# A change to a kernel

A Trainium2 kernel in raw Bass. Each change is traced through the code before it is run; then its result is given, and at the end why.

## The inputs

From the reference program:

~~~python
D_MODEL = 1024
BATCH = 1
SEQ = 1024
DEPTH = 1
DEC_BATCH = 8
DEC_SEQ = 1
PAST_LEN = 4096
PAGE_SIZE = 128
GLA_HEADS = 4
GLA_DK = 64
GLA_DV = 128
GLA_GATE_RANK = 16
GLA_GATE_TEMP = 16.0
GLA_CHUNK = 64
NSA_HEADS = 8
NSA_KV_HEADS = 2
NSA_GROUP = NSA_HEADS // NSA_KV_HEADS
NSA_HEAD_DIM = 64
CMP_LEN = 32
CMP_STRIDE = 16
CMP_HIDDEN = 128
SEL_BLOCK = 64
SEL_TOPK = 16
WINDOW = 512
NSA_QBLK = 64
D_FF = 4 * D_MODEL
EPS = 1e-6
NEG_SCORE = -1e9
FORCE_SCORE = 1e9
GLA_QK_W = GLA_HEADS * GLA_DK
GLA_V_W = GLA_HEADS * GLA_DV
NSA_Q_W = NSA_HEADS * NSA_HEAD_DIM
NSA_KV_W = NSA_KV_HEADS * NSA_HEAD_DIM
MIX_WIDTH = GLA_V_W + NSA_Q_W
IN_SIZES = (GLA_QK_W, GLA_QK_W, GLA_V_W, GLA_V_W, GLA_GATE_RANK, NSA_Q_W, 6 * NSA_KV_W, 3 * NSA_HEADS)
IN_WIDTH = 2 * GLA_QK_W + 2 * GLA_V_W + GLA_GATE_RANK + NSA_Q_W + 6 * NSA_KV_W + 3 * NSA_HEADS
kernel_name = 'hymba_gla_nsa_sandwich_decoder_step'
~~~

The reference program's inputs, by name, type and shape:

~~~text
x_prompt: float32 [1, 1024, 1024]
x_sample: float32 [8, 1, 1024]
cache_nsa_kv: float32 [1, 320, 128, 4, 2, 64]
state_nsa_win: float32 [1, 8, 512, 2, 2, 64]
state_gla: float32 [1, 8, 4, 64, 128]
page_table: int32 [8, 32]
norm_mix_pre: float32 [1, 1024]
norm_mix_post: float32 [1, 1024]
w_in: float32 [1, 1024, 2856]
w_gla_gate: float32 [1, 16, 256]
b_gla_gate: float32 [1, 256]
gla_norm: float32 [1, 128]
w_cmpk_1: float32 [1, 32, 64, 128]
pe_cmpk: float32 [1, 32, 64]
w_cmpk_2: float32 [1, 128, 64]
w_cmpv_1: float32 [1, 32, 64, 128]
pe_cmpv: float32 [1, 32, 64]
w_cmpv_2: float32 [1, 128, 64]
w_out: float32 [1, 1024, 1024]
norm_ffn_pre: float32 [1, 1024]
norm_ffn_post: float32 [1, 1024]
w_ff_up: float32 [1, 1024, 4096]
w_ff_down: float32 [1, 4096, 1024]
~~~

## The kernel

This version passes the check below. Parts that the changes do not touch are left out, as marked.

~~~python
from contextlib import ExitStack
import concourse.bass as bass
from concourse import mybir
FP32 = mybir.dt.float32
INT32 = mybir.dt.int32
ALU = mybir.AluOpType
ACT = mybir.ActivationFunctionType
AX = mybir.AxisListType
ds = bass.ds
D = 1024
T = 1024
B = 8
N = T + B
P = 128
KD = D // P
CH = N // 3
PAST = 4096
# ... lines 18 to 24 left out
CLEN, CSTR, CHID = 32, 16, 128
# ... lines 26 to 38 left out
NCS = (PAST + 1 - CLEN) // CSTR + 1
# ... lines 40 to 58 left out
def layout(nc, ctx, M):
    def sb(name, shape, dt=FP32):
        return ctx.enter_context(nc.sbuf_tensor(name, shape, dt))
    M.X = sb("X", [P, QT, D])
    M.hT = sb("hT", [P, KD, N])
    M.Zf = sb("Z", [P, 24 * N])
    M.Z = M.Zf[:, :].rearrange("p (a n) -> p a n", n=N)
    M.ring = sb("ring", [P, 4096])
    M.wt = M.ring[:, :].rearrange("p (s k c) -> p s k c", s=2, c=P)
    M.srow = sb("srow", [P, 4128])
    M.misc = sb("misc", [P, 2560])
    M.Xs = M.misc[0:B, 0:D]
    M.rows = M.srow[:, 0:2 * D].rearrange("p (a d) -> p a d", a=2)
    M.norm_steps = 0
    M.dense = None
    M.ident = sb("ident", [P, P])
    M.ones = sb("ones", [P, P])
    M.nw = sb("nw", [P, 2, KD])
    M.eps = sb("eps", [P, 1])
    M.one = sb("one", [P, 1])
    M.gn = sb("gn", [P, 1])
    M.bg = sb("bg", [P, 2])
    M.wg = sb("wg", [RANK, 256])
    M.gt = sb("gt", [P, QT, NGATE])
    M.sg = sb("sg", [B, 3, B])
    M.zs = sb("zs", [P, 22, B])
    M.pn = sb("pn", [1, 2 * H])
    M.pages = M.Z[:, Z_Q, 0:B * NPAGES].bitcast(INT32)
    M.idx = sb("idx", [P, B * 4], mybir.dt.uint32)
    M.pick = sb("pick", [P, 8], mybir.dt.uint32)
    M.PS = ctx.enter_context(nc.psum_tensor("PS", [P, 8, 512], FP32))
    M.wsm = M.Zf[:, 23 * N:23 * N + KD * (RANK + NGATE)].rearrange("p (k c) -> p k c", k=KD)
    M.mid_steps = 0
    M.sems = {}
# ... lines 93 to 96 left out
    M.sem = sem
    M.passing = []
    def sem_of_stage(name):
        M.sems[name] = nc.alloc_semaphore(name=name)
        M.passing.append(name)
        return M.sems[name]
    M.sem_of_stage = sem_of_stage
def end_of_stage(nc, M):
    nc.clear_and_free_semaphores([M.sems.pop(name) for name in M.passing])
    M.passing = []
def phase_load(nc, M, A, block):
# ... lines 108 to 112 left out
    def _(pool):
# ... lines 114 to 116 left out
        pool.memset(M.ident[:, :], 0.0).then_inc(c0, 1)
        pool.wait_ge(c0, 1)
        pool.affine_select(out=M.ident[:, :], in_=M.ident[:, :], compare_op=ALU.not_equal, fill=1.0,
# ... lines 120 to 139 left out
CW = HN // 2
KQ = 4
M1, M2, M6, M5, M7, M3, M4 = range(7)
# ... lines 143 to 155 stand in the diff
        b, NP = self.base, len(self.kinds)
        return dict(prod=b["prod"] + 7 * NP, sums=b["sums"] + 4 * NP,
                    act=b["act"] + sum(len(self.on_act(i)) for i in range(NP)),
# ... lines 159 to 165 stand in the diff
        return tuple(e for e in self.order(n) if self.kinds[n] == "add" or e in ADDED)
    def wait_loaded(self, eng, n):
        eng.wait_ge(self.ready[n % 2], self.base["load"][n % 2] + 16 * sum(self.parts[n % 2:n + 1:2]))
    def wait_sums(self, eng, n, count):
        eng.wait_ge(self.sums_r, self.base["sums"] + 4 * n + count)
# ... lines 171 to 177 left out
    def wait_product(self, eng, n, e):
        eng.wait_ge(self.prod, self.base["prod"] + 7 * n + self.order(n).index(e) + 1)
# ... lines 180 to 183 left out
def bank_of(M, n, e):
    return {M1: 2 * (n % 2), M6: 2 * (n % 2), M7: 2 * (n % 2), M4: 2 * (n % 2), M2: 2 - 2 * (n % 2),
            M5: 6, M3: 6}[e]
# ... lines 187 to 190 left out
    return x.rearrange("p (c n) -> p c n", n=CW)
def weight_sums(nc, pool, st, w, n):
    if n >= 1:
        st.wait_product(pool, n - 1, M5)
    pool.tensor_tensor(st.s1, block(w, 1, 0), block(w, 1, 1), ALU.add).then_inc(st.sums_r, 1)
    st.wait_sums(pool, n, 1)
    pool.tensor_tensor(st.s2, st.s1, block(w, 0, 0), ALU.subtract).then_inc(st.sums_r, 1)
    pool.tensor_tensor(block(w, 1, 0), block(w, 0, 0), block(w, 1, 0), ALU.subtract).then_inc(st.sums_r, 1)
    if n >= 1:
        st.wait_product(pool, n - 1, M3)
    st.wait_sums(pool, n, 2)
    pool.tensor_tensor(st.s4, block(w, 0, 1), st.s2, ALU.subtract).then_inc(st.sums_r, 1)
def seven_products(nc, M, pe, st, n, data, before):
# ... lines 204 to 206 left out
    operands = {M1: (block(w, 0, 0), b11), M2: (block(w, 0, 1), b21), M6: (st.s2, t2), M5: (st.s1, t1),
                M7: (block(w, 1, 0), t3), M3: (st.s4, b22), M4: (block(w, 1, 1), t4)}
    for e in st.order(n):
        a, b = operands[e]
        before(e)
        if e == M1 and n >= 1:
            st.wait_moved(pe, n - 1, M2)
        if e == M2 and n >= 1:
            st.wait_moved(pe, n - 1, M4)
        if e == M6:
            st.wait_moved(pe, n, M1)
            st.wait_sums(pe, n, 2)
        if e == M5 and n >= 1:
            st.wait_moved(pe, n - 1, M3)
            st.wait_sums(pe, n, 1)
        if e == M7:
            st.wait_moved(pe, n, M6)
            st.wait_sums(pe, n, 3)
        if e == M3:
            st.wait_moved(pe, n, M5)
            st.wait_sums(pe, n, 4)
        if e == M4:
            st.wait_moved(pe, n, M7)
        for k in range(KQ):
            for c in range(2):
                last = nc.tensor.matmul(M.PS[:, bank_of(M, n, e) + c, 0:CW], a[:, k, :], b[:, k, c * CW:(c + 1) * CW],
                                        start=e in (M1, M2, M5) and k == 0, stop=k == KQ - 1, skip_group_check=True)
        last.then_inc(st.prod, 1)
def place(tile0, tile1, e):
    tile = tile0 if e in (M1, M2, M6, M3) else tile1
    return tile[:, 0:HN] if e in (M1, M2, M4) else tile[:, HN:N]
class Norm:
    def __init__(self, nc, M, use, front, back, early):
        self.nc, self.M, self.use, self.front, self.back, self.early = nc, M, use, front, back, early
        self.order = (tuple(range(QT + 1)), (5, 6, 7, QT, 4, 0, 1, 2, 3), (0, 1, 2, 3, 7, QT, 6, 5, 4))[use]
# ... lines 242 to 288 left out
    def turn(self, pe, i):
        nc, M, n, t = self.nc, self.M, self.toks(i), self.order[i]
        if self.use == 2:
            M.nested.wait_last(pe, i)
        else:
            last = len(M.dense.kinds) - 1
            if i == 0:
                for e in (M3, M7):
                    M.dense.wait_moved(pe, last, e)
            if t == 0:
                for e in (M2, M4):
# ... lines 300 to 312 left out
        for k in range(KD):
            done = nc.tensor.transpose(M.PS[0:n, b + k // 4, (k % 4) * P:(k % 4 + 1) * P],
                                       M.Z[:, 16 + k, t * P:t * P + n], M.ident[:, :])
# ... lines 316 to 345 left out
def phase_norms(nc, M, A, O, block, norm, feed=None):
    NT, dense, use, front, back = QT + 1, M.dense, norm.use, norm.front, norm.back
    toks, junk, diag, st = norm.toks, norm.junk, norm.diag, norm.st
# ... lines 349 to 354 left out
    def _(sp):
# ... lines 356 to 370 left out
        elif back is not None:
            nest = M.nested
            for s in range(2):
                dense.wait_product(sp, KD // 2 - 2 + s, M4)
# ... lines 375 to 390 left out
    def _(pe):
        def turn_back(i):
# ... lines 393 to 453 left out
    def _(dve):
        def diagonal(i):
# ... lines 456 to 464 left out
            nc.vector.tensor_scalar(diag[0:n, i % 2, 0:n], M.ident[0:n, 0:n], r, None, ALU.mult).then_inc(dgr, 1)
# ... lines 466 to 499 left out
    K.pm, K.c32, K.off, K.ptf = scratch[:, 177:178], scratch[:, 178:179], scratch[:, 179:180], scratch[:, 180:244]
    K.which = M.X[:, 7, 7972 - 7 * D:7980 - 7 * D]
    return K
def gate_seg(M, a, h, n=HN):
# ... lines 504 to 510 left out
def phase_project(nc, M, A, O):
    NP, HT2, S, G4 = 11, T // 2, M.sem, H // KVH
# ... lines 513 to 524 left out
    M.pe = M.misc[:, 192:224].rearrange("p (v j) -> p v j", v=2)
    M.w2 = M.misc[:, 224:352].rearrange("p (v d) -> p v d", v=2)
    M.slope = M.misc[:, 608:616].rearrange("p (k g) -> p k g", k=KVH)
    M.qsc = M.misc[:, 616:620]
    M.nsl = M.misc[:, 620:628].rearrange("p (g k x) -> p g k x", g=G4, k=KVH)
    M.tri = M.misc[:, 628:756]
    M.eg = M.misc[:, 2400:2416].rearrange("p (b a) -> p b a", a=2)
    M.ends = M.misc[:, 2432:2464].rearrange("p (a c) -> p a c", a=2)
    M.state = Xf[:, 0:2048].rearrange("p (b a v) -> p b a v", b=B, a=2)
    M.w1 = M.ring[:, :].rearrange("p (v j f) -> p v j f", v=2, f=CHID)
# ... lines 535 to 539 left out
    st = M.Zf[:, (Z_Q + 2) * N:(Z_Q + 2) * N + 1536].rearrange("p (s c) -> p s c", s=2)
# ... lines 541 to 566 left out
    with nc.Block() as block_:
        @block_.sync
        def _(sp):
            def store(t):
# ... lines 571 to 587 left out
            for n in range(2, NP):
                for t in in_slots(7 * (n - 2), 7 * (n - 1)):
                    store(t)
                st_.wait_product(sp, n - 2, M4)
# ... lines 592 to 617 left out
            st_.wait_product(sp, NP - 2, M4)
            sp.dma_start(M.w1[:, 1, :, :], A["w_cmpv_1"][0].rearrange("(j q) d f -> (q d) j f", q=2)).then_inc(w1_l, 16)
            st_.wait_product(sp, NP - 1, M5)
            sp.dma_start(M.state, A["state_gla"][0].rearrange("b (a q) k v -> (q k) b a v", q=2)).then_inc(st_l, 16)
            st_.wait_product(sp, NP - 1, M4)
# ... lines 623 to 670 left out
        def _(pe):
# ... lines 672 to 693 left out
            def kv_rows(t):
                n = P if t < QT else B
                if t == 0:
                    st_.wait_moved(pe, AT_KV, M4)
                    st_.wait_moved(pe, AT_KV, M3)
                else:
                    pe.wait_ge(*by(t - 1))
                for j in range(6):
                    nc.tensor.transpose(M.PS[0:n, 4 + j // 4, (j % 4) * P:(j % 4 + 1) * P],
                                        M.Z[:, Z_KV + j, t * P:t * P + n], M.ident[:, :]).then_inc(turned, 1)
                if t < QT:
                    nc.tensor.transpose(M.PS[:, 5, 256:256 + 40], M.Z[0:40, Z_SM, t * P:t * P + n],
                                        M.ident[0:40, 0:40]).then_inc(turned, 1)
            small_products()
            for n in range(NP):
                def before(e):
                    if n == 0 and e in (M6, M5, M7, M4):
                        pe.wait_ge(hsum, {M6: 2, M5: 2, M7: 3, M4: 4}[e])
# ... lines 712 to 720 left out
        def _(act):
            def kv_rows(t):
# ... lines 723 to 726 left out
                if s == 0:
# ... lines 728 to 731 left out
                    nc.scalar.activation(st[0:n, s, 512:768], M.PS[0:n, 5, 0:256], ACT.Copy).then_inc(rows[0], 1)
# ... lines 733 to 763 left out
            def sigmoid(h):
                if h >= 2:
                    act.wait_ge(t1r, h - 1)
                if h % 2 == 0:
                    st_.wait_moved(act, AT_R + h // 2, M4)
                    st_.wait_moved(act, AT_R + h // 2, M3)
                nc.scalar.activation(sig[h % 2], M.Z[:, Z_GR + h, :], ACT.Sigmoid).then_inc(sgm, 1)
            for n in range(NP):
                for e in range(7):
                    slot = 7 * n + e
                    if slot == 0:
                        act.wait_ge(small, 1)
                        for h in range(2):
                            nc.scalar.activation(M.Z[0:RANK + NGATE, Z_SM, h * HN:(h + 1) * HN]
                                                 .rearrange("p (c n) -> p c n", n=CW),
                                                 M.PS[64 * h:64 * h + RANK + NGATE, 4 + 2 * h:6 + 2 * h, 0:CW],
                                                 ACT.Copy).then_inc(smv, 1)
# ... lines 781 to 811 left out
                    if n < AT_Q:
                        nc.scalar.activation(out, bank_view(M, n, e), ACT.Copy).then_inc(st_.act, 1)
# ... lines 814 to 818 left out
        def _(dve):
# ... lines 820 to 843 left out
            def decayed_queries():
                st_.wait_moved(dve, 0, M4)
                st_.wait_moved(dve, 0, M3)
# ... lines 847 to 850 left out
            def decayed_keys():
                st_.wait_moved(dve, AT_K, M4)
                st_.wait_moved(dve, AT_K, M3)
# ... lines 854 to 931 left out
            for n in range(NP):
                for e in range(7):
# ... lines 934 to 966 left out
                    st_.wait_moved(dve, n, {M2: M1, M7: M5, M3: M6}[e])
# ... lines 968 to 974 left out
def phase_mid(nc, M, A, O):
    S, K, G4 = M.sem, M.K, H // KVH
# ... lines 977 to 993 left out
    M.hb = M.misc[:, 604:606]
    M.kcT, M.vcp = M.misc[:, 0:NCP], M.misc[:, 64:64 + P]
    hid = M.misc[:, 352:352 + 4 * NCP].rearrange("p (v h n) -> p v h n", v=2, h=2)
    RS, RW, RC = M.srow[:, 0:RSEL], M.srow[:, RSEL:RSEL + RWIN], M.srow[:, RSEL + RWIN:RSEL + RWIN + RCMP]
    DS, OB, X, VT, KT = 0, 2, 4, 6, 7
# ... lines 999 to 1012 left out
    with nc.Block() as block:
# ... lines 1014 to 1071 left out
        def _(pe):
# ... lines 1073 to 1115 left out
            def outputs(t):
# ... lines 1117 to 1135 left out
            def turn_back(t):
# ... lines 1137 to 1195 left out
        def _(act):
            def vk_new():
# ... lines 1198 to 1200 left out
                nc.scalar.activation(kr, M.PS[0:B, KT, 0:256], ACT.Copy).then_inc(vke, 1)
            def vk(t):
# ... lines 1203 to 1206 left out
                if t - 2 in CONV_AT:
# ... lines 1208 to 1210 left out
                    nc.scalar.activation(M.hb[:, v:v + 1], M.PS[:, KT, 256 + 2 * NCP:257 + 2 * NCP], ACT.Copy).then_inc(hbr, 1)
                nc.scalar.activation(kltk[:, t % 2], M.PS[:, KT, 0:256].rearrange("p (a n) -> p a n", n=P), ACT.Copy)\
                  .then_inc(vke, 1)
            def out(t):
# ... lines 1215 to 1217 left out
                nc.scalar.activation(Osb[:, t % 2].rearrange("p (q a) n -> p q (a n)", q=2), M.PS[:, OB:OB + 2, 0:256],
                                     ACT.Copy).then_inc(oev, 1)
# ... lines 1220 to 1254 left out
        def _(dve):
# ... lines 1256 to 1289 left out
            def sums(t):
# ... lines 1291 to 1364 left out
def phase_attend(nc, M, A, O, block):
    PW = T + RWIN + 64
    SEL0, WIN0, CMP0 = 0, T, T + RWIN
    CMP, SEL, WINB = 0, 1, 2
# ... lines 1369 to 1411 left out
    M.all_groups, M.all_units = first_group[NSU], NSU
# ... lines 1413 to 1462 left out
    def _(act):
        def exps(n, g, k):
# ... lines 1465 to 1474 left out
        def move(n, j):
# ... lines 1476 to 1479 left out
            nc.scalar.activation(ptile[gc % 4][0:w, :], M.PS[0:w, 4 + gc % 2, :], ACT.Copy).then_inc(moved[0], 1)
# ... lines 1481 to 1570 left out
    def _(pe):
# ... lines 1572 to 1589 left out
        def turn(n, j):
# ... lines 1591 to 1597 left out
            for kvh in range(KVH):
                for g in range(2):
                    last = nc.tensor.transpose(M.PS[0:w, 4 + gc % 2, (2 * kvh + g) * P:(2 * kvh + g + 1) * P],
                                               p_of(n, g, kvh)[:, c:c + w], M.ident[:, :])
            last.then_inc(turned, 1)
        def values(n, j):
# ... lines 1604 to 1614 left out
        for n in range(-2, NSU):
            J = stages(n)
            for i in range(J):
                for j in pair(n, i):
                    turn(n, j)
                for j in pair(n, i - 1):
                    values(n, j)
# ... lines 1622 to 1624 left out
            for j in pair(n, J - 1):
                values(n, j)
def phase_sample(nc, M, A, O, block_, norm):
    K, S = M.K, M.sem
    NG, NS, NPAIR, R, NT4 = 8, 4, B // 2, 16, 8
    EVENS, NODD = 128, NCS // 2
    Zf, Xf = M.Zf, M.X[:, :, :].rearrange("p a n -> p (a n)")
    Xq = Xf.rearrange("p (q x) -> p q x", x=HD)
    X, st_mix = M.mix, M.mix.st
# ... lines 1634 to 1640 left out
    hid = M.srow[:, 512:512 + 4 * NCS].rearrange("p (v h n) -> p v h n", v=2, h=2)
# ... lines 1642 to 1644 left out
    kcT, kwT = Zf[:, 23728:23728 + NCS], Zf[:, 23984:24496]
    tab2 = Zf[0:R, 24496:24756].rearrange("p (a j) -> p a j", a=NPAIR)
    tab1, pint, pflt = Zf[0:R, 22112:22177], Zf[0:R, 22180:22308].bitcast(INT32), Zf[0:R, 22308:22436]
    marks, places, pages_of = Zf[0:R, 22436:22501], Zf[0:R, 22504:22520], Zf[0:R, 22520:22536]
    tags, spread = Zf[0:R, 22536:22552], Zf[0:R, 22552:22616].rearrange("p (c s) -> p c s", c=4)
# ... lines 1650 to 1652 left out
    pcT = M.misc[:, 64:96].rearrange("p (n x) -> p n x", n=2)
    Sw = [M.misc[:, 352:481], M.misc[:, 606:735]]
    pc = M.misc[0:R, K.spare:K.spare + 256]
    imp = M.misc[0:R, K.spare + 256:K.spare + 256 + NSELS]
    st = M.misc[:, K.spare + 322:2560]
    mm, neg, lsum, w2c, selb = st[:, 4:6], st[:, 6:8], st[:, 8:10], st[:, 10:12], st[:, 72:80]
    ynew = st[:, 110:238].rearrange("p (g x) -> p g x", g=4)
    cmax, cneg, csum, crec, top, Mx = st[0:R, 28:29], st[0:R, 29:30], st[0:R, 30:31], st[0:R, 31:32], st[0:R, 32:40], st[0:2, 40:72]
    win = A["state_nsa_win"][0].rearrange("b (c p) w h d -> b w p c (h d)", p=P)
    def tail(p, at, n, rows=P):
        base = 18496 if p < NPAIR - 1 else 0
# ... lines 1664 to 1696 left out
    epe, eact, edve = S("choice_on_tensor"), S("choice_on_scalar"), S("choice_on_vector")
# ... lines 1698 to 1703 left out
    CEX, PCV = range(1, 3)
    SNV, CMX, IMR, LST, PCG, IDX, SEL = range(1, 8)
# ... lines 1706 to 1714 left out
    def choice_act(p, what):
        return 2 * p + what
    def choice_dve(p, what):
        return 7 * p + what
    def on_pe(p, what):
        return 12 * p + what
    def on_act(p, what):
        return 8 * p + what
    def on_dve(p, what):
# ... lines 1724 to 1730 stand in the diff
    def sequences(tau, off):
        b = tau - off
        return b // 16 if b >= 0 and b % 16 == 0 and b // 16 < B else None
# ... lines 1734 to 1742 left out
    def mix_bank(n, e):
        return 4 if e in (M5, M3) else bank_of(M, n, e)
    def mix_view(n, e):
        return M.PS[:, mix_bank(n, e):mix_bank(n, e) + 2, 0:256]
    def mix_place(n, e):
        tile = M.Z[:, 16 + 2 * n + (e not in (M1, M2, M6, M3)), :]
        return tile[:, 0:512] if e in (M1, M2, M4) else tile[:, 512:1024]
    def mix_halves(n, e):
        return mix_place(n, e).rearrange("p (c n) -> p c n", c=2)
    def late_bank(p):
        return 5 if p < NPAIR - 1 else 7
# ... lines 1754 to 1756 left out
    def _(pool):
# ... lines 1758 to 1764 left out
        def pick(p, q):
            if q == 0:
                pool.wait_ge(edve, choice_dve(p, IDX))
# ... lines 1768 to 1778 left out
        pool.iota(tab2[:, :, 0:64].rearrange("p a (m e) -> p a m e", e=2), pattern=[[0, NPAIR], [2048, 32], [1025, 2]],
# ... lines 1780 to 1795 left out
        for tau in range(LAST):
            for q in range(4):
                if pairs(tau, PICK0 + 2 * q) is not None:
                    pick(pairs(tau, PICK0 + 2 * q), q)
# ... lines 1800 to 1803 left out
            for n in range(KD // 2):
                if tau == (136 if n == 0 else MIX0 + 12 + 14 * (n - 1)):
# ... lines 1806 to 1808 left out
    def _(sp):
        def window_rows(p):
            if p >= 1:
                sp.wait_ge(tpe, on_pe(p - 1, PV))
            if p == NPAIR - 1:
# ... lines 1814 to 1840 left out
        for b2 in range(2):
            sp.dma_start(pint[8 * b2:8 * b2 + 8, :].rearrange("p (a m) -> p a m", a=NPAIR),
                         table[b2:b2 + 1].to_broadcast([8, NPAIR, NPAGES])).then_inc(pgl, 16)
        for tau in range(LAST):
            if sequences(tau, 14) is not None and sequences(tau, 14) + 1 < B:
# ... lines 1846 to 1852 stand in the diff
                sp.wait_ge(xt, NG * B)
                mix_weights(sp, M, A, 0)
                sp.dma_start(M.hT[:, 4:8, 0:T], kept_rows(O)[:, 4:8, :]).then_inc(back, 16)
                mix_weights(sp, M, A, 1)
            if tau == 140:
                sp.wait_ge(conv, on_conv(B, 0))
                for i in range(2):
                    out_weights(i)
            for n in range(2, KD // 2):
# ... lines 1862 to 1868 stand in the diff
                mix_loads(sp, M, A)
    @block_.tensor
    def _(pe):
        def conv_piece(b, i):
# ... lines 1873 to 1897 left out
        def window_keys(b):
# ... lines 1899 to 1901 left out
            for c in range(4):
                last = nc.tensor.transpose(M.PS[:, 2, c * P:(c + 1) * P], wK[:, c, :], M.ident[:, :])
            last.then_inc(kwt, 1)
        def window_scores(b):
# ... lines 1906 to 1908 left out
            if b >= 2 and b % 2 == 0:
                pe.wait_ge(eact, choice_act(b // 2 - 1, PCV))
# ... lines 1911 to 1914 left out
        def compressed_keys(b):
# ... lines 1916 to 1918 left out
            for h in range(2):
                last = nc.tensor.matmul(M.PS[h * HD:(h + 1) * HD, 3, 0:NCS], M.w2[:, 0, :], hid[:, 0, h, :],
                                        start=True, stop=True)
            last.then_inc(kc, 1)
        def compressed_scores(b):
            pe.wait_ge(kcv, b + 1)
            if b % 2 == 1:
                pe.wait_ge(edve, choice_dve(b // 2, SNV))
            elif b >= 2:
                pe.wait_ge(edve, choice_dve(b // 2 - 1, SEL))
            nc.tensor.matmul(M.PS[0:32, 7, 0:NCS], K.Qz[:, b, :], kcT, start=True, stop=True).then_inc(cs, 1)
        def compressed_values(b):
            pe.wait_ge(gel, 4 * b + 4)
            pe.wait_ge(kcv, b + 1)
            for n in range(2):
                w = min(P, NCS - n * P)
# ... lines 1935 to 1938 left out
        def new_scores(p):
# ... lines 1940 to 1945 left out
        def group_sum(p):
            pe.wait_ge(edve, choice_dve(p, IMR))
            nc.tensor.matmul(M.PS[0:R, 7, 256:320], K.gsum, imp[:, 0:64], start=True, stop=True).then_inc(epe, 1)
        def spread_places(p):
            pe.wait_ge(edve, choice_dve(p, LST))
            for c in range(4):
                last = nc.tensor.matmul(M.PS[32 * c:32 * c + 32, 7, 320:328], M.ident[0:R, 0:32],
                                        places[:, 8 * (c // 2):8 * (c // 2) + 8],
                                        start=True, stop=True)
            last.then_inc(epe, 1)
# ... lines 1956 to 1966 stand in the diff
            pe.wait_ge(joined, 4 * p + q + 1)
            if q == 0 and p >= 1:
                pe.wait_ge(tact, on_act(p - 1, OV))
            if q >= 1:
                pe.wait_ge(tact, on_act(p, q))
            for t in range(4):
                c = 4096 * b2 + 256 * (4 * half + t)
                last = nc.tensor.transpose(M.PS[:, 6, t * P:(t + 1) * P], Xf[:, c:c + P], M.ident[:, :])
            last.then_inc(tpe, 1)
        def block_products(p, b2):
            pe.wait_ge(tact, on_act(p, KM1 if b2 == 0 else KM3))
# ... lines 1978 to 1984 stand in the diff
                                        skip_group_check=True)
            last.then_inc(tpe, 1)
        def turn_maxima(p):
            pe.wait_ge(tdve, on_dve(p, SSM))
            nc.tensor.transpose(M.PS[0:2, 6, 0:P], mm, M.ident[:, :]).then_inc(tpe, 1)
        def turn_back(p):
            pe.wait_ge(tdve, on_dve(p, NRP))
            nc.tensor.matmul(M.PS[:, late_bank(p), 498:500], maxima_row(p), M.ident[0:2, 0:2], start=True, stop=True).then_inc(tpe, 1)
        def sums(p):
            pe.wait_ge(tact, on_act(p, EX))
            nc.tensor.matmul(M.PS[:, late_bank(p), 496:498], K.cmat, lsum, start=True, stop=True).then_inc(tpe, 1)
        def turn_probs(p):
            for k in range(2):
                nc.tensor.transpose(M.PS[:, 6, k * P:(k + 1) * P], block_scores(p)[:, k * P:(k + 1) * P], M.ident[:, :])
            nc.tensor.transpose(M.PS[:, 6, 2 * P:3 * P], Sw[p % 2][:, 0:P], M.ident[:, :])
            nc.tensor.transpose(M.PS[0:1, 6, 3 * P:4 * P], Sw[p % 2][:, P:P + 1], M.ident[:, :]).then_inc(tpe, 1)
        def values(p):
# ... lines 2002 to 2019 left out
        def outputs(p):
# ... lines 2021 to 2023 left out
            pe.wait_ge(eact, choice_act(p, PCV))
            Osb = branch_outputs(p).rearrange("p (b w x) -> p b w x", b=2, w=2)
            for b2 in range(2):
                b = 2 * p + b2
                y = M.PS[:, late_bank(p), 468 + H * b2:468 + H * (b2 + 1)]
                for n in range(2):
                    w = min(P, NCS - n * P)
                    nc.tensor.matmul(y, vc[0:w, b % 4, n, :], pcT[0:w, n, H * b2:H * (b2 + 1)], start=(n == 0), stop=False)
# ... lines 2032 to 2034 left out
        def mix_piece(s, part):
            n, e = mix_slot(s)
            w = pair_slot(M, n)
            a, x = {M1: (block(w, 0, 0), X.h11), M2: (block(w, 0, 1), X.h21), M6: (st_mix.s2, X.t2),
                    M5: (st_mix.s1, X.t1), M7: (block(w, 1, 0), X.t3), M3: (st_mix.s4, X.h22),
                    M4: (block(w, 1, 1), X.t4)}[e]
            if part == 0:
                st_mix.wait_loaded(pe, n)
                if n == 0 and e == M1:
                    pe.wait_ge(cmb, on_cmb(B - 1, 1, 3))
                    pe.wait_ge(first, 2 * B)
                if n == 0 and e == M2:
                    pe.wait_ge(back, 16)
                    pe.wait_ge(kwe, B)
# ... lines 2049 to 2055 stand in the diff
                if e == M1 and n >= 1:
                    st_mix.wait_moved(pe, n - 1, M2)
                if e == M2 and n >= 1:
                    st_mix.wait_moved(pe, n - 1, M4)
                if e == M6:
                    st_mix.wait_moved(pe, n, M1)
                    st_mix.wait_sums(pe, n, 2)
                if e == M5:
                    if n >= 1:
                        st_mix.wait_moved(pe, n - 1, M3)
                    st_mix.wait_sums(pe, n, 1)
                if e == M7:
                    st_mix.wait_moved(pe, n, M6)
                    st_mix.wait_sums(pe, n, 3)
                if e == M3:
                    st_mix.wait_moved(pe, n, M5)
                    st_mix.wait_sums(pe, n, 4)
                if e == M4:
                    st_mix.wait_moved(pe, n, M7)
            for k in (2 * part, 2 * part + 1):
                for c in range(2):
                    last = nc.tensor.matmul(M.PS[:, mix_bank(n, e) + c, 0:256], a[:, k, :], x[:, k, 256 * c:256 * (c + 1)],
                                            start=e in (M1, M2, M5) and k == 0, stop=k == KQ - 1, skip_group_check=True)
            if part == 1:
                last.then_inc(st_mix.prod, 1)
        def new_rows_out():
            pe.wait_ge(tact, on_act(NPAIR - 1, YV))
            pe.wait_ge(wol, 16 * 6)
            for k in range(KD):
# ... lines 2085 to 2091 left out
        for tau in range(LAST):
            b, i = divmod(tau - CONV, 16)
            if 0 <= b < B:
                conv_piece(b, i)
            for off, what in ((13, window_keys), (15, window_scores), (23, compressed_keys), (24, compressed_scores),
# ... lines 2097 to 2112 stand in the diff
            if tau == NEW_AT:
                new_rows_out()
            if tau == TURN_AT:
# ... lines 2116 to 2121 left out
    def _(act):
        def move_first(b, v):
# ... lines 2124 to 2127 left out
            nc.scalar.activation(hid_half(v, 1), w[:, :, 1:EVENS], ACT.Copy)
            nc.scalar.activation(hid_half(v, 0), w, ACT.Copy).then_inc(first, 1)
# ... lines 2130 to 2133 left out
        def move_window_keys(b):
# ... lines 2135 to 2137 left out
            nc.scalar.activation(kwT, M.PS[:, 2, :], ACT.Copy).then_inc(kwe, 1)
        def move_compressed_keys(b):
# ... lines 2140 to 2142 left out
            nc.scalar.activation(kcT, M.PS[:, 3, 0:NCS], ACT.Copy).then_inc(kcv, 1)
        def move_compressed_values(b):
# ... lines 2145 to 2147 left out
            for n in range(2):
                w = min(P, NCS - n * P)
                last = nc.scalar.activation(vc[0:w, b % 4, n, :], M.PS[0:w, 3, n * P:(n + 1) * P], ACT.Copy)
            last.then_inc(vcv, 1)
        def exp_compressed(p):
            act.wait_ge(edve, choice_dve(p, CMX))
            nc.scalar.activation(pc[:, 0:NCS], pc[:, 0:NCS], ACT.Exp, bias=cneg, accum_out=csum).then_inc(eact, 1)
        def move_compressed_probs(p):
# ... lines 2156 to 2163 stand in the diff
            if half == 0:
                act.wait_ge(newrow[b2], 32 * (p + 1))
            nc.scalar.activation(second_head_keys(b2, half, 0), second_head_keys(b2, half, 1), ACT.Copy).then_inc(joined, 1)
        def move_keys(p, q):
# ... lines 2168 to 2172 left out
            nc.scalar.activation(keys_of(p)[:, 512 * (q % 2):512 * (q % 2 + 1)], M.PS[:, 6, :], ACT.Copy).then_inc(tact, 1)
        def exps(p):
# ... lines 2175 to 2177 left out
        def move_probs(p):
            act.wait_ge(tpe, on_pe(p, PTT))
            nc.scalar.activation(new_probs(p), M.PS[0:1, 6, 3 * P:3 * P + 32], ACT.Copy)
            nc.scalar.activation(turned_probs(p).rearrange("p k x -> p (k x)"), M.PS[:, 6, 0:3 * P], ACT.Copy)\
              .then_inc(tact, 1)
        def move_values(p):
            act.wait_ge(tpe, on_pe(p, PV))
            nc.scalar.activation(branch_outputs(p), M.PS[:, 6, :], ACT.Copy).then_inc(tact, 1)
        def store(p):
# ... lines 2187 to 2189 left out
            for k in range(KVH):
                r = slice(k * HD, (k + 1) * HD)
                last = nc.scalar.activation(ynew[r, :, 24 + 2 * p:26 + 2 * p].rearrange("p g b -> p b g"),
                                            M.PS[r, late_bank(p), 468:468 + 2 * H].rearrange("p (b h) -> p b h", b=2)
                                            [:, :, k * G:(k + 1) * G], ACT.Copy)
            last.then_inc(tact, 1)
        for tau in range(LAST):
# ... lines 2197 to 2199 left out
            for off, v in ((14, 0), (17, 1)):
                if sequences(tau, off) is not None:
                    move_first(sequences(tau, off), v)
# ... lines 2203 to 2218 stand in the diff
                act.wait_ge(newp, 1)
                nc.scalar.activation(M.rows[:, 1, :].rearrange("p (h n) -> p h n", h=2), M.PS[:, 6:8, :], ACT.Copy)\
                  .then_inc(newm, 1)
# ... lines 2222 to 2224 left out
            s, part = divmod(tau - MIX0 - 2, 2)
            if 0 <= s < NMIX and part == 0:
                n, e = mix_slot(s)
                if e in st_mix.on_act(n):
                    st_mix.wait_product(act, n, e)
                    nc.scalar.activation(mix_halves(n, e), mix_view(n, e), ACT.Copy).then_inc(st_mix.act, 1)
    @block_.vector
    def _(dve):
# ... lines 2233 to 2252 left out
        def page_tables():
# ... lines 2254 to 2260 left out
            f = pflt.rearrange("p (a m e) -> p a m e", a=NPAIR, e=1).to_broadcast([R, NPAIR, NPAGES, 2])
# ... lines 2262 to 2281 left out
        def move_compressed_scores(b):
# ... lines 2283 to 2288 left out
            nc.vector.tensor_tensor(pc[:, 0:NCS], M.PS[0:R, 7, 0:NCS], K.cmpb[0:R, :] if b % 2 == 0 else pc[:, 0:NCS],
                                    ALU.add).then_inc(csv, 1)
        def move_new_scores(p):
# ... lines 2292 to 2295 left out
            nc.vector.tensor_copy(Sw[p % 2][0:32, P:P + 1], M.PS[0:32, 7, 464:465]).then_inc(edve, 1)
        def max_compressed(p):
            dve.wait_ge(csv, 2 * p + 2)
            ch(nc.vector.reduce_max(cmax, pc[:, 0:NCS], AX.X))
            nc.vector.tensor_scalar_mul(cneg, cmax, -1.0).then_inc(edve, 1)
        def importance(p):
            dve.wait_ge(eact, choice_act(p, CEX))
            ch(nc.vector.reciprocal(crec, csum))
            ch(nc.vector.tensor_scalar(pc[:, 0:NCS], pc[:, 0:NCS], crec, None, ALU.mult))
            ch(nc.vector.reduce_sum(imp[:, 0:64], pc.rearrange("h (s n) -> h s n", n=4), AX.X))
            nc.vector.tensor_tensor(imp[:, 1:64], imp[:, 1:64], pc[:, 3:252:4], ALU.add).then_inc(edve, 1)
        def select(p):
            dve.wait_ge(epe, choice_pe(p, GS))
            ch(nc.vector.tensor_copy(imp[:, 0:64], M.PS[0:R, 7, 256:320]))
# ... lines 2310 to 2322 left out
            nc.vector.tensor_tensor(spread, tags.rearrange("p (c s) -> p c s", c=1).to_broadcast([R, 4, R]),
                                    M.ident[0:R, 0:13:4].rearrange("p (c s) -> p c s", s=1).to_broadcast([R, 4, R]),
                                    ALU.mult).then_inc(edve, 1)
            nc.vector.tensor_scalar(pc[:, 0:NCS], pc[:, 0:NCS], K.gcm[:, p:p + 1], None, ALU.mult).then_inc(edve, 1)
        def indices(p):
# ... lines 2328 to 2334 left out
            nc.vector.tensor_scalar(M.pick[:, 0:8], first16, 16.0, lane16, ALU.mult, ALU.add).then_inc(edve, 1)
        def place_bias(p):
            if p >= 1:
                dve.wait_ge(tpe, on_pe(p - 1, PTT))
            if p == NPAIR - 1:
# ... lines 2340 to 2345 left out
            last.then_inc(edve, 1)
        def score_maxima(p):
            dve.wait_ge(tpe, on_pe(p, SC1))
            dve.wait_ge(edve, choice_dve(p, SEL))
# ... lines 2350 to 2353 left out
        def maxima(p):
# ... lines 2355 to 2359 left out
        def negate(p):
            dve.wait_ge(tpe, on_pe(p, BK))
            nc.vector.tensor_copy(neg, M.PS[:, late_bank(p), 498:500]).then_inc(tdve, 1)
        def weights(p):
# ... lines 2364 to 2383 left out
        nc.vector.memset(pc[:, NCS:256], 0.0)
        for tau in range(LAST):
# ... lines 2386 to 2393 left out
                    sum_blocks(sequences(tau, off), c)
            for off, what, v in ((19, odd_outputs, 0), (22, even_outputs, 0), (25, odd_outputs, 1), (27, even_outputs, 1)):
                if sequences(tau, off) is not None:
                    what(sequences(tau, off), v)
# ... lines 2398 to 2408 stand in the diff
                if tau == at:
                    mix_sum(i)
            s, part = divmod(tau - MIX0 - 2, 2)
            if 0 <= s < NMIX and part == 0:
                n, e = mix_slot(s)
                if e in st_mix.on_dve(n):
                    st_mix.wait_product(dve, n, e)
                    st_mix.wait_moved(dve, n, {M2: M1, M7: M5, M3: M6}[e])
                    nc.vector.tensor_tensor(mix_halves(n, e), mix_view(n, e), mix_halves(n, e), ALU.add)\
                      .then_inc(st_mix.dve, 1)
# ... lines 2419 to 2425 stand in the diff
    X.t2, X.t3, X.t4 = (M.Zf[:, 10304 + 2048 * i:12352 + 2048 * i].rearrange("p (k n) -> p k n", k=KQ) for i in range(3))
    return X
def mix_loads(sp, M, A):
    load_x(sp, M, A)
    sp.dma_start(M.rows[:, 0, :], A["norm_mix_post"].to_broadcast([P, D])).then_inc(M.sem("rows_loaded"), 16)
def mix_weights(sp, M, A, n):
    st, w, c = M.mix.st, pair_slot(M, n), slice(2 * n * P, 2 * (n + 1) * P)
# ... lines 2433 to 2435 left out
    for q in range(KVH):
        sp.dma_start(w[q * HD:(q + 1) * HD, KQ:KD, :], nsa[q, :, :, c]).then_inc(st.ready[n % 2], 16)
# ... lines 2438 to 2440 left out
ROUNDS = DFF // (KD * P)
class Nested:
# ... lines 2443 to 2456 left out
    def __init__(self, M):
        self.M = M
# ... lines 2459 to 2461 left out
        self.last, self.relu = M.sem("nested_last"), M.sem("nested_relu")
# ... lines 2463 to 2478 left out
        sums = [M.misc[:, 512 * i:512 * (i + 1)] for i in (2, 3, 4, 0, 1)] + [Xf[:, a:a + 512] for a in (2048, 2560, 3072)]
        self.last_sums = [M.Zf[:, 14592 + 512 * i:15104 + 512 * i].rearrange("p (k c) -> p k c", k=2) for i in range(3)]
        self.wsum = [x.rearrange("p (k c) -> p k c", k=2) for x in sums]
        self.dsum = [M.srow[:, 1032 + 2 * HB * i:1032 + 2 * HB * (i + 1)].rearrange("p (k n) -> p k n", k=2) for i in range(6)]
        self.B = [M.Zf[:, 8256 + KQ * HN * i:8256 + KQ * HN * (i + 1)].rearrange("p (k n) -> p k n", n=HN) for i in range(2)]
# ... lines 2484 to 2487 left out
    def by_act(n, e):
        return n % RNG == 0 and e in (M1, M6, M5, M4)
# ... lines 2490 to 2504 left out
    def weights(self, n):
# ... lines 2506 to 2512 left out
    def part(self, x, e):
        return self.inner(x, *{M1: (0, 0), M2: (0, 0), M6: (0, 1), M5: (1, 1), M7: (1, 1), M3: (0, 1), M4: (1, 0)}[e])
    def bank(self, n, e):
        turn = 2 * (n // 2 % 2)
        return (turn if e in (M1, M6, M7, M4) else 2 - turn) + 4 * (1 - n % 2)
    def view(self, n, e):
        return self.M.PS[:, self.bank(n, e):self.bank(n, e) + 2, 0:HB]
# ... lines 2520 to 2523 left out
    def wait_product(self, eng, n, e):
        eng.wait_ge(self.prod, self.rank[n, e])
    def wait_chain(self, eng, n):
        self.wait_product(eng, n, M4)
# ... lines 2528 to 2531 left out
    def wait_out(self, eng, n):
        self.wait_read(eng, n, M4)
        self.wait_read(eng, n, M3)
# ... lines 2535 to 2557 left out
    def wait_last(self, eng, i):
        n = RNG * ROUNDS - 2
        if i == 0:
            eng.wait_ge(self.last, 2)
            self.wait_read(eng, n, M3)
        if i == 1:
            self.wait_read(eng, n, M4)
        if i == 4:
            self.wait_read(eng, n + 1, M3)
        if i == 6:
            self.wait_read(eng, n + 1, M4)
class Feed:
# ... lines 2570 to 2572 left out
        self.nc, self.M, self.N_, self.norm, self.hwr = nc, M, M.nested, norm, M.sem("hT_written")
# ... lines 2574 to 2578 left out
    def begin_pe(self, pe, i, front):
        if i == 8:
            pe.wait_ge(self.hwr, QT + 1 + 5)
            front.wait_read(pe, QT)
            self.product(pe, 0, M1)
        if i == 9:
            front.wait_read(pe, QT - 1)
            self.product(pe, 0, M2)
        if i == 10:
            self.product(pe, 0, M6)
        if i == 11:
            self.product(pe, 0, M5)
    def begin_act(self, act, i):
        if i == 9:
            self.copy(act, 0, M1)
# ... lines 2594 to 2610 left out
    def transform_weights(self, pool, g, what, p, second=False):
# ... lines 2612 to 2619 left out
    def weight_sum(self, pool, g, j, i):
# ... lines 2621 to 2624 left out
        elif at >= 8:
            N_.wait_product(pool, (at - 8) // 3, (M6, M7, M3)[(at - 8) % 3])
# ... lines 2627 to 2636 left out
    def product(self, pe, n, e):
        N_, nc, M = self.N_, self.nc, self.M
        g, j = divmod(n, RNG)
        a, b = N_.weights(n), N_.data(n)
        if e == M1:
# ... lines 2642 to 2649 left out
            if n >= 2:
                N_.wait_read(pe, n - 2, M3)
            x, y = N_.winner(a, 0, 0), N_.inner(b, 0, 0)
        if e == M2:
            if n >= 2:
                N_.wait_read(pe, n - 2, M4)
            x, y = N_.winner(a, 1, 0), N_.inner(b, 1, 0)
        if e == M6:
            N_.wait_read(pe, n, M1)
# ... lines 2659 to 2661 left out
        if e == M5:
            N_.wait_read(pe, n, M2)
            x, y = N_.winner(a, 0, 1), N_.inner(b, 0, 1)
        if e == M7:
            N_.wait_read(pe, n, M6)
# ... lines 2667 to 2669 left out
        if e == M3:
            N_.wait_read(pe, n, M5)
            N_.wait_w(pe, g, f"s4{j}")
            x, y = N_.s(n, 2), N_.inner(b, 1, 1)
        if e == M4:
            N_.wait_read(pe, n, M7)
# ... lines 2676 to 2682 left out
    def copy(self, act, n, e):
        N_ = self.N_
        N_.wait_product(act, n, e)
        self.nc.scalar.activation(N_.part(N_.u(1, 0), e), N_.view(n, e), ACT.Copy).then_inc(N_.act, 1)
# ... lines 2687 to 2699 left out
    def data_sum(self, dve, n, i):
# ... lines 2701 to 2703 left out
        if i == 0:
# ... lines 2705 to 2708 left out
            if n >= 2:
                N_.wait_product(dve, n - 2, M6)
                N_.wait_t(dve, n - 2, 2)
            self.add((n, 0), N_.t(n, 0), N_.inner(b, 1, 1), N_.inner(b, 0, 1), ALU.subtract)
        if i == 1:
            if n >= 2:
                N_.wait_product(dve, n - 2, M7)
            N_.wait_t(dve, n, 0)
            self.add((n, 1), N_.t(n, 1), N_.t(n, 0), N_.inner(b, 0, 0), ALU.subtract)
        if i == 2:
            if n >= 2:
                N_.wait_product(dve, n - 2, M4)
# ... lines 2721 to 2730 left out
    def move(self, dve, n, e):
# ... lines 2732 to 2736 left out
        if not first:
            N_.wait_read(dve, n, {M2: M1, M7: M5, M3: M6}[e])
# ... lines 2739 to 2835 left out
def phase_ffn(nc, M, A, O, block_, feed):
# ... lines 2837 to 2840 left out
    def _(sp):
# ... lines 2842 to 2874 left out
        N_.wait_product(sp, NC - 2, M3)
# ... lines 2876 to 2881 left out
    def _(pool):
        transform, whole, sums = feed.transform_weights, feed.whole, feed.weight_sums
# ... lines 2884 to 2944 left out
    def _(act):
        for g in range(ROUNDS):
# ... lines 2947 to 2955 left out
            if g == 0:
                act.wait_ge(hwr, 2 * (QT + 1))
                nothing = M.one[:, 0:1].rearrange("p (k x) -> p k x", x=1).to_broadcast([P, KQ, HN])
                for m, t in ((0, 0), (1, 1), (0, 1), (1, 0)):
                    nc.scalar.activation(N_.y(m, t), nothing, ACT.Copy, scale=0.0).then_inc(N_.zero, 1)
# ... lines 2961 to 3007 left out
    M = Mem()
# ... lines 3009 to 3011 left out
        M.packed = nc.dram_tensor("packed_rows", [pool_rows // 8, 8 * 2 * KVH * HD], FP32).ap()
        M.packed_blocks = nc.dram_tensor("packed_blocks", [pool_rows // 4, 4 * 2 * KVH * HD], FP32).ap()
# ... lines 3014 to 3019 left out
        M.nested = Nested(M)
# ... lines 3021 to 3048 left out
~~~

## The check

Each version is built for the chip and then run in the instruction-level simulator with its race detector on. The run must end, and the outputs must be finite and agree with the reference within bounds. A version can fail by a data race, a semaphore race, a deadlock, NaN or inf, wrong values, a read of memory that it has not written, or a refusal by the build. The simulator fills memory that was never written with NaN and refuses most reads of bytes that still belong to an earlier tile.

## Change 1, to the kernel above

~~~diff
--- before.py
+++ after.py
@@ -143,13 +143,14 @@
 SPREAD = (M1, M6, M5, M4)
 ADDED = (M2, M7, M3)
 SECOND_HALF_FIRST = (M1, M5, M6, M3, M7, M2, M4)
+SUMS_FIRST = (M5, M1, M2, M6, M7, M3, M4)
 class Seven:
     def __init__(self, M, kinds, parts, sums, before=None):
         self.ready = [M.sem(f"pair{s}_loaded") for s in range(2)]
         self.prod, self.sums_r = M.sem("product_done"), M.sem("weights_summed")
         self.act, self.dve = M.sem("product_moved_act"), M.sem("product_moved_dve")
         self.kinds, self.parts, NP = kinds, parts, len(kinds)
-        self.last = None
+        self.last = self.opening = None
         self.s1, self.s2, self.s4 = (sums[:, i * 512:(i + 1) * 512].rearrange("p (k c) -> p k c", c=P) for i in range(3))
         self.base = dict(prod=0, act=0, dve=0, sums=0, load=[0, 0]) if before is None else before.end()
     def end(self):
@@ -159,7 +160,7 @@
                     dve=b["dve"] + sum(len(self.on_dve(i)) for i in range(NP)),
                     load=[b["load"][s] + 16 * sum(self.parts[s::2]) for s in range(2)])
     def order(self, n):
-        return SECOND_HALF_FIRST if n == self.last else tuple(range(7))
+        return SECOND_HALF_FIRST if n == self.last else SUMS_FIRST if n == self.opening else tuple(range(7))
     def on_act(self, n):
         return tuple(e for e in self.order(n) if e in SPREAD) if self.kinds[n] != "add" else ()
     def on_dve(self, n):
@@ -1724,7 +1725,7 @@
         return 4 * p + what
     def product(kind, v):
         return M.PS[:, v if kind is VV else int(kind is WV), 0:256].rearrange("p (h n) -> p h n", h=2)
-    CONV, MIX0, PICK0 = 11, 11 + 16 * B, 29
+    CONV, MIX0, PICK0 = 11, 11 + 16 * B, 31
     NMIX = 7 * (KD // 2)
     NEW_AT, TURN_AT = MIX0 + 2 * (NMIX - 2), MIX0 + 2 * (NMIX - 1)
     LAST = MIX0 + 2 * NMIX + 2
@@ -1846,7 +1847,7 @@
                 window_keys(sequences(tau, 14) + 1)
             if pairs(tau, 27) is not None:
                 window_rows(pairs(tau, 27))
-            for b2, off in ((0, 32), (1, 36)):
+            for b2, off in ((0, 34), (1, 38)):
                 if pairs(tau, off) is not None:
                     new_rows(pairs(tau, off), b2)
             if tau == 128:
@@ -1862,7 +1863,7 @@
                 if tau == MIX0 + 14 * (n - 1):
                     st_mix.wait_product(sp, n - 2, M4)
                     mix_weights(sp, M, A, n)
-            if tau == 16 * (B - 1) + 55:
+            if tau == 16 * (B - 1) + 57:
                 sp.wait_ge(tact, on_act(NPAIR - 1, YV))
                 for i in range(2, 4):
                     out_weights(i)
@@ -1956,11 +1957,13 @@
             nc.tensor.matmul(M.PS[:, 7, 328:392], M.ones[0:R, :], spread.rearrange("p c s -> p (c s)"),
                              start=True, stop=True).then_inc(epe, 1)
         def turn_compressed(p):
-            pe.wait_ge(edve, choice_dve(p, PCG))
+            pe.wait_ge(edve, choice_dve(p, PCG if p < NPAIR - 1 else SEL))
             pe.wait_ge(wsv, 2 * p + 2)
             for n in range(2):
                 w = min(P, NCS - n * P)
-                last = nc.tensor.transpose(M.PS[0:w, 4, P + n * R:P + (n + 1) * R], pc[:, n * P:n * P + w], M.ident[0:R, 0:R])
+                bank = 4 if p < NPAIR - 1 else 7
+                last = nc.tensor.transpose(M.PS[0:w, bank, P + n * R:P + (n + 1) * R], pc[:, n * P:n * P + w],
+                                           M.ident[0:R, 0:R])
             last.then_inc(epe, 1)
         def turn_blocks_keys(p, q):
             b2, half = divmod(q, 2)
@@ -1978,7 +1981,7 @@
             if p >= 1:
                 pe.wait_ge(tact, on_act(p - 1, YV))
             if p == NPAIR - 1:
-                pe.wait_ge(edve, choice_dve(p, SEL))
+                pe.wait_ge(eact, choice_act(p, PCV))
             for c in range(4):
                 last = nc.tensor.matmul(M.PS[32 * c:32 * c + 32, late_bank(p), 0:256], K.Qz[:, 2 * p + b2, :],
                                         keys_of(p)[:, 256 * c:256 * (c + 1)], start=(b2 == 0), stop=(b2 == 1),
@@ -2049,7 +2052,7 @@
                     pe.wait_ge(vcv, B)
                 if n == 0 and e == M5:
                     pe.wait_ge(wsv, B)
-                    pe.wait_ge(eact, choice_act(NPAIR - 1, PCV))
+                    pe.wait_ge(eact, choice_act(NPAIR - 2, PCV))
                     pe.wait_ge(tact, on_act(NPAIR - 2, YV))
                 if n == 0 and e in (M5, M6, M7, M4):
                     pe.wait_ge(X.hsum, {M5: 1, M6: 2, M7: 3, M4: 4}[e])
@@ -2097,16 +2100,16 @@
                               (28, compressed_values)):
                 if sequences(tau, off) is not None:
                     what(sequences(tau, off))
-            for off, what in ((10, new_scores), (26, group_sum), (28, spread_places), (29, turn_compressed)):
+            for off, what in ((10, new_scores), (27, group_sum), (30, spread_places), (30, turn_compressed)):
                 if pairs(tau, off) is not None:
                     what(pairs(tau, off))
-            for q, off in ((0, 38), (1, 39), (2, 42), (3, 43)):
+            for q, off in ((0, 40), (1, 41), (2, 44), (3, 45)):
                 if pairs(tau, off) is not None:
                     turn_blocks_keys(pairs(tau, off), q)
-            for b2, off in ((0, 41), (1, 45)):
+            for b2, off in ((0, 43), (1, 47)):
                 if pairs(tau, off) is not None:
                     block_products(pairs(tau, off), b2)
-            for off, what in ((46, turn_maxima), (47, turn_back), (49, sums), (49, turn_probs), (51, values), (53, outputs)):
+            for off, what in ((48, turn_maxima), (49, turn_back), (51, sums), (51, turn_probs), (53, values), (55, outputs)):
                 if pairs(tau, off) is not None:
                     what(pairs(tau, off))
             s, part = divmod(tau - MIX0, 2)
@@ -2156,8 +2159,9 @@
             act.wait_ge(epe, choice_pe(p, PCT))
             if p >= 1:
                 act.wait_ge(tpe, on_pe(p - 1, YT))
-            nc.scalar.activation(pcT[:, 0, :], M.PS[:, 4, P:P + R], ACT.Copy)
-            nc.scalar.activation(pcT[0:NCS - P, 1, :], M.PS[0:NCS - P, 4, P + R:P + 2 * R], ACT.Copy).then_inc(eact, 1)
+            bank = 4 if p < NPAIR - 1 else 7
+            nc.scalar.activation(pcT[:, 0, :], M.PS[:, bank, P:P + R], ACT.Copy)
+            nc.scalar.activation(pcT[0:NCS - P, 1, :], M.PS[0:NCS - P, bank, P + R:P + 2 * R], ACT.Copy).then_inc(eact, 1)
         def join_keys(p, q):
             b2, half = divmod(q, 2)
             act.wait_ge(picked[q], 32 * (p + 1))
@@ -2203,16 +2207,16 @@
             for off, what in ((13, move_window_keys), (23, move_compressed_keys), (28, move_compressed_values)):
                 if sequences(tau, off) is not None:
                     what(sequences(tau, off))
-            for off, what in ((24, exp_compressed), (29, move_compressed_probs)):
+            for off, what in ((24, exp_compressed), (30, move_compressed_probs)):
                 if pairs(tau, off) is not None:
                     what(pairs(tau, off))
-            for q, off in ((0, 36), (1, 37), (2, 40), (3, 41)):
+            for q, off in ((0, 38), (1, 39), (2, 42), (3, 43)):
                 if pairs(tau, off) is not None:
                     join_keys(pairs(tau, off), q)
-            for q, off in ((0, 38), (1, 39), (2, 42), (3, 43)):
+            for q, off in ((0, 40), (1, 41), (2, 44), (3, 45)):
                 if pairs(tau, off) is not None:
                     move_keys(pairs(tau, off), q)
-            for off, what in ((47, exps), (49, move_probs), (51, move_values), (53, store)):
+            for off, what in ((49, exps), (51, move_probs), (53, move_values), (55, store)):
                 if pairs(tau, off) is not None:
                     what(pairs(tau, off))
             if tau == NEW_AT + 1:
@@ -2398,11 +2402,11 @@
             for off, what in ((15, move_window_scores), (24, move_compressed_scores)):
                 if sequences(tau, off) is not None:
                     what(sequences(tau, off))
-            for off, what in ((10, move_new_scores), (24, max_compressed), (25, importance), (26, select), (28, indices),
-                              (28, place_bias)):
+            for off, what in ((10, move_new_scores), (24, max_compressed), (25, importance), (28, select), (30, indices),
+                              (30, place_bias)):
                 if pairs(tau, off) is not None:
                     what(pairs(tau, off))
-            for off, what in ((45, score_maxima), (46, maxima), (47, negate), (49, weights)):
+            for off, what in ((47, score_maxima), (48, maxima), (49, negate), (51, weights)):
                 if pairs(tau, off) is not None:
                     what(pairs(tau, off))
             for i, at in enumerate((129, 134, 142, 145)):
@@ -2419,7 +2423,7 @@
 def mix_views(M):
     X = M.mix = Mem()
     X.st = M.dense = Seven(M, ["first"] * (KD // 2), [3] * (KD // 2), M.srow[:, 2048:3584], M.dense)
-    X.st.last = KD // 2 - 1
+    X.st.last, X.st.opening = KD // 2 - 1, 0
     X.hsum = M.sem("mix_summed")
     X.h11, X.h12, X.h21, X.h22 = (M.hT[:, h * KQ:(h + 1) * KQ, t * 512:(t + 1) * 512] for h in range(2) for t in range(2))
     X.t1 = X.h12
~~~

### Trace

1. The diff in order:
- `SUMS_FIRST = (M5, M1, M2, M6, M7, M3, M4)`, the field `opening`, and a third case in `order(n)`; every index taken from `order` changes for that product (`prod`, and the act and dve counts).
- `PICK0` goes from 29 to 31; `new_rows` to 34/38; the output weights load to +57.
- `turn_compressed` for the last pair waits for SEL and uses bank 7, columns 128 to 160, instead of bank 4.
- `block_products` for the last pair waits for PCV instead of SEL.
- `mix_piece`, n=0, M5: the `eact` wait drops from the last pair's PCV to pair NPAIR-2's.
- Tau offsets on PE, Act and DVE move by 1 or 2; `move_compressed_probs` reads bank 7 for the last pair.
- `X.st.opening = 0`.

2. Who sees the new order? `opening` is None for the other `Seven` objects, and `n == None` is false, so only mix product 0 changes. Its order is M5, M1, M2, M6, M7, M3, M4, with `prod` ranks 1 to 7 above base. `on_act(0)` becomes (M5, M1, M6, M4); `on_dve(0)` stays (M2, M7, M3). The lengths are unchanged, so `end()` totals hold.

3. Do the accumulation chains survive? `start` is set for M1, M2 and M5 at k=0. M5 and M3 use banks 4 and 5; M1, M6, M7, M4 use banks 0 and 1; M2 uses banks 2 and 3. M6 follows M1, M7 follows M6, M4 follows M7 and M3 follows M5, each with its `wait_moved`. DVE adds M2 after M1, M7 after M5 and M3 after M6. All predecessors come earlier in the new order. This holds.

4. Tau positions. `max_compressed` waits `csv` 2p+2, and `compressed_scores(2p+1)` is issued at 24+16(2p+1), so pair work must sit at about 16+32p+off; `16*(B-1)+57` beside `store` at 55 agrees. The definition of `pairs` is left out. For p=3 the base is 112: `select` 140, `indices` and `spread_places` 142, picks 143, 145, 147, 149, block products 155 and 159, `outputs` 167. MIX0 = 139, so M5 is issued at 139, M1 at 141, M2 at 143, M6 at 145.

5. Is bank 7 safe for the last pair's turned probabilities? Columns 128 to 160 held the scores of `compressed_scores(7)`, which DVE moved before CMX, and SEL comes later on DVE. `block_products(3, 0)` writes columns 0 to 256 of bank 7 with start set, but first waits PCV, the Act copy out of bank 7. Mix M5 needs bank 4 and no longer needs the last pair's PCV, since that pair leaves bank 4. The wait for pair 2's PCV and YV covers the earlier users of banks 4 and 5, and `wsv` B covers the window scores. Lines 2340 to 2345 in `place_bias` are left out, so its last-pair wait is not judged.

6. Do M5's operands exist at tau 139? `X.hsum` 1 comes from `mix_sum` at tau 129. `wait_sums(pe, 0, 1)` covers `s1`, whose Pool sums are issued at tau 136. M1's waits on `cmb` and `first` guard banks 0 and 1, which M5 does not write. Whether M5's destination, Zf 18056 to 18568, still holds convolution data is decided by lines left out.

7. Who else depends on the rank of M5? `weight_sums` for n>=1 begins `st.wait_product(pool, n - 1, M5)`, then writes `s1`, waits sums 1, and writes `s2` with `pool.tensor_tensor(st.s2, st.s1, block(w, 0, 0), ...)`. The next product wait, M3, comes only before `s4`. Is the write of `s2` ordered after M6 of product n-1, the only reader of `st_mix.s2`?
- Natural order: M6 has rank 3 and M5 rank 4, so waiting for M5 also covers M6.
- New order, n=1: `wait_product(pool, 0, M5)` is `prod >= base + 1`. M6 of product 0 has rank 4. The wait passes with M1, M2 and M6 still to run.
- n=2: product 1 has natural order, rank 4 of M5 covers M6. n=3: the same. The last product's order has no successor.
The exposed case is n=1 alone.

8. Can another wait close it? The buffer is single: `s2` is the second 512 columns of srow 2048 to 3584, that is 2560 to 3072, shared by all n. Pool issues the n=1 sums at tau 151, but tau is only issue order within an engine. Just before are the last pair's picks. The first waits `choice_dve(3, IDX)`, which depends on PE's `spread_places(3)` at tau 142. That proves PE reached tau 142, while M6 starts at 145. The weights of product 1 are issued by sync at tau 128, so their load does not depend on M6. `st.wait_sums(pool, 1, 1)` and `wait_sums(pool, 1, 2)` are Pool's own counts. Lines 1758 to 1764, 1768 to 1778 and 1806 to 1808 are left out; nothing printed there orders Pool behind M6. The Trainium skill's architecture page says engines run in parallel and synchronize only through semaphores, so unsynced access to the same memory is a real hazard.

9. Effect: M6 of product 0 reads `st_mix.s2` with only `wait_sums(pe, 0, 2)`, a minimum that later increments also satisfy. Pool may already have put product 1's sum there. The detector should see a PE read and a Pool write of srow 2560 to 3072 with no order between them. Were it unseen, finite wrong values could follow.

10. Is there a cycle? PE's M5 waits for pair 2's YV, stored at tau 16+64+55 = 135, for `hsum` from 129 and sums from 136. All lie before tau 139 and none needs M5. `wait_product(sp, 0, M4)` is rank 7 still, so weight slot 0 is not reused early. `s4` waits M3 rank 6, and `s1` waits its own reader M5. No cycle shows in the printed lines.

11. Weighing: the bank 7 move is covered by SEL and PCV, and the counts stay consistent. The open place is `s2`: moving M5 ahead of M6 breaks the implied coverage in `weight_sums` at n=1. It is unordered on every schedule by the printed waits. The forecast is a data race on SBUF between Pool's sum and PE's M6.

Verdict before the run: it fails with a data race (chance of passing: 9 in 100).

### Result

The version failed with a data race.

~~~text
RaceCondition: Single-core race (core 0)
WRITE(srow) without proper synchronization with prior op READ(srow) which is PE instruction #3082, but this WRITE is only synchronized with PE instructions through #3066.
Prior Instruction I-7426 :  PE Matmult out=[dt.float32@PS_set+512:[[4096, 128], [1, 256]]] in=[dt.float32@Z_set+10560:[[24768, 128], [1, 256]], dt.float32@srow_set+2560:[[4128, 128], [1, 128]]] start_tensor_calc=False stop_tensor_calc=False tile_size=(128, 128) tile_position=(0, 0) 
Current Instruction I-6288 :  PL TensorTensor wait:S[weights_summed]>=49 out=[dt.float32@srow_set+2560:[[4128, 128], [1, 512]]] in=[dt.float32@srow_set+2048:[[4128, 128], [1, 512]], dt.float32@ring_set+2048:[[4096, 128], [256, 4], [1, 128]]] op=AluOpType.subtract  update:S[weights_summed]++1
Prior Instruction Traceback:
  File
~~~

## Trying a fix

Steps 7 to 9 found it. `weights_summed` >= 49 is 44 for eleven earlier products plus 4 * 1 + 1: Pool's `s2` at n=1, srow 2560. PE's #3082 is M6 of product 0 reading it; Pool is ordered only through #3066. Pool must wait for M6 before `s2`.

~~~diff
--- before.py
+++ after.py
@@ -196,4 +196,6 @@
     pool.tensor_tensor(st.s1, block(w, 1, 0), block(w, 1, 1), ALU.add).then_inc(st.sums_r, 1)
     st.wait_sums(pool, n, 1)
+    if n >= 1:
+        st.wait_product(pool, n - 1, M6)
     pool.tensor_tensor(st.s2, st.s1, block(w, 0, 0), ALU.subtract).then_inc(st.sums_r, 1)
     pool.tensor_tensor(block(w, 1, 0), block(w, 0, 0), block(w, 1, 0), ALU.subtract).then_inc(st.sums_r, 1)
~~~

M6 is the only reader of `s2`, and its last matmul raises `prod`, so the write now follows all its reads. M6 of product 0 needs only sums of n=0, so no cycle is added; in natural order the wait is already implied. No count changes. Other buffers keep waits on their own readers. The remaining risk is a hidden second fault, such as later bank 7 work or the early M5 destination; passing is likely. Chance of passing: 87 in 100.

The patched version passed the check.

The run confirms that, in the simulator, the added wait removes the race and shows no second fault; it was not run on a chip. It cures the reuse and keeps the change whole. Where it stands, it also holds back Pool's next subtraction, into `block(w, 1, 0)`, which M6 of the earlier product does not read. Outside mix product 0's successor the wait is already implied. It could also stand at the head of `weight_sums`. The forecast's "M6 is the only reader of `s2`" is false: Pool's `s4` subtraction reads it too, covered by `st.wait_sums(pool, n, 1)`.

## Why change 1 failed

The deciding rule is in the code: a count on `prod` covers only products at or below the awaited rank. Before the change M6 preceded M5 in that order, so the wait that protects `s1` also protected `s2`, which had no product wait of its own. The Trainium skill's architecture page calls unsynced access to the same memory a real hazard, so a chip could multiply by product 1's sum.

The trace in hindsight. Step 7 decided it, and step 8 rightly saw that the printed link through IDX and `spread_places(3)` ends before M6. Step 7 overstates one point: M6 is not the only reader of `s2`, since Pool's `s4` subtraction reads it as well; Pool's wait on its own sums orders that read. Step 1 overstates another: M7, M3 and M4 keep ranks 5, 6 and 7 on `prod`, M4 keeps its place in `on_act(0)`, and `on_dve(0)` is unchanged, as step 2 partly says. The forecast rests on neither. The result settles that the left-out Pool lines do not order the write behind M6. The doubts in step 5 (`place_bias`) and step 6 (M5's destination) rested on left-out lines; the patched version adds nothing there and passes, so the simulator finds no fault in them.

To carry over. When products that share one counting semaphore are reordered, recheck each wait on a product's rank for every buffer read or overwritten after it, because a wait on a formerly later product may have covered another reader or writer silently.
